# A change to a kernel

A Trainium2 kernel in raw Bass. Each change is traced through the code before it is run; then its result is given, and at the end why.

## The inputs

From the reference program:

~~~python
D_MODEL = 1024
BATCH = 1
SEQ = 256
DEPTH = 1
D_A = D_MODEL
K_A = 3
D_B = D_MODEL
K_B = 31
N_MEM = 256
N_HEADS = 4
HEAD_DIM = D_MODEL // N_HEADS
D_ATT = N_HEADS * HEAD_DIM
N_BRANCH = 3
D_FF = 2816
K_F = 3
EPS = 1e-6
IN_SPLITS = (3 * D_A, 3 * D_A + 2 * D_B, 3 * D_A + 2 * D_B + D_ATT)
D_IN = 3 * D_A + 2 * D_B + D_ATT + N_BRANCH * D_MODEL
DEPTH_2 = 2
GRID_W = 64
HEAD_DIM_2 = 64
Q_BLOCK = 128
ROPE_THETA = 10000.0
A_HEADS = 8
A_KV_HEADS = 2
B_HEADS = 8
B_Q_RANK = 384
B_KV_RANK = 256
B_NOPE = 64
B_ROPE = 32
B_V = 64
C_HEADS = 16
C_WIN_ROWS = 8
C_WIN_COLS = 16
D_FF_2 = 4 * D_MODEL
A_Q = A_HEADS * HEAD_DIM_2
A_KV = A_KV_HEADS * HEAD_DIM_2
EVEN_SPLITS = (A_Q, A_Q + A_KV, A_Q + 2 * A_KV, A_Q + 2 * A_KV + B_Q_RANK,
               A_Q + 2 * A_KV + B_Q_RANK + B_KV_RANK)
EVEN_IN = A_Q + 2 * A_KV + B_Q_RANK + B_KV_RANK + B_ROPE
MIX_WIDTH = A_HEADS * HEAD_DIM_2 + B_HEADS * B_V
C_WIDTH = C_HEADS * HEAD_DIM_2
N_EVEN = (DEPTH_2 + 1) // 2
def setup_inputs(seed=0):
    out = dict(first_inputs(seed))
    for name, value in second_inputs(seed + 1).items():
        if name != "x":
            out[name + "_2"] = value
    return out
def setup_inputs(seed=0):
    import zlib
    import numpy as np
    out = dict(_drawn_inputs(seed))
    spreads = {}
    factors = {'norm_mem_g': 8.0,
     'b_gate': 8.0,
     'conv_b_bias': 3.004,
     'ln_b_g': 6.469,
     'ln_b_b': 6.22,
     'norm_ffn_g': 3.825,
     'norm_mix_2': 3.0,
     'ev_a_q_norm_2': 8.0,
     'ev_a_k_norm_2': 8.0,
     'ev_b_q_norm_2': 8.0,
     'ev_b_kv_norm_2': 8.0,
     'od_rpb_2': 5.035}
    for name, (base, spread) in spreads.items():
        noise = np.random.default_rng([zlib.crc32(name.encode()), seed]).standard_normal(out[name].shape)
        drawn = base * np.exp(spread * noise) if base else spread * noise
        out[name] = __import__('jax').numpy.asarray(drawn.astype(out[name].dtype))
    for name, factor in factors.items():
        out[name] = (out[name] * factor).astype(out[name].dtype)
    return out
~~~

## The kernel

This version passes the check below. Parts that the changes do not touch are left out, as marked.

~~~python
import itertools
from contextlib import ExitStack
import concourse.bass as bass
from concourse import mybir
F32 = mybir.dt.float32
F32R = mybir.dt.float32r
ACT = mybir.ActivationFunctionType
ALU = mybir.AluOpType
AX = mybir.AxisListType
P = 128
S = 256
T = S // P
D = 1024
KD = D // P
# ... lines 15 to 17 left out
BW = 512
# ... lines 19 to 56 left out
PHASES = [
# ... lines 58 to 65 left out
    ("n_ffn2b", MID4), ("ffn2b", HIGH4),
# ... lines 67 to 75 left out
        for bank, n in used.items():
            count[bank] += n
    return uses
USES = earlier_bank_uses()
def fill_read(kind, c):
    n = B_FILLS.index(next(f for f in B_FILLS if f[1:] == (kind, c)))
# ... lines 82 to 88 left out
POW_NORMS = ["n_mix", "n_mem", "n_ffn", "fin1", "n_mix2a", "n_mix2b", "fin2"]
RESIDUAL_ORDER = ((0, 0), (1, 0), (0, 1), (1, 1))
FINAL_ORDER = ((0, 0), (0, 1), (1, 0), (1, 1))
NORMS = ["n_mix", "n_mem", "n_ffn", "fin1", "n_mix2a", "n_ffn2a", "n_mix2b", "n_ffn2b", "fin2"]
# ... lines 93 to 96 left out
def two_blocks(nc, d, out):
    with ExitStack() as ctx:
        def sb(name, shape, dt=F32):
            return ctx.enter_context(nc.sbuf_tensor(name, shape, dt))
        def sem(name):
            return ctx.enter_context(nc.semaphore(name))
# ... lines 103 to 109 left out
        x = sb("x", [P, T, D])
# ... lines 111 to 125 left out
        ps = ctx.enter_context(nc.psum_tensor("ps", [P, 8, BW], F32))
        ms, rr = stat[:, 18:36], stat[:, 36:54]
        ss = stat[:, 192:228].rearrange("p (n m) -> p n m", m=2)
        ln_v, ln_rs = stat[:, 228:230], stat[:, 230:232]
        sm = stat[:, 232:250]
        mhalf = stat[:, 54:74]
# ... lines 132 to 138 left out
        def bank(b, a=0, z=BW):
            return ps[:, b, a:z]
        mem_rows = merged[:, :].rearrange("p (t n) -> p t n", t=T)
        vec_rows = gates[0:NV, 0:D]
        cwf_rows = gates[0:FT, D:D + K_F * P]
# ... lines 144 to 161 left out
        gfin = merged[:, 0:1024]
        xn = gates[:, 1536:3584].rearrange("p (t n) -> p t n", t=T)
        xfin = gates[:, 2880:4928].rearrange("p (t n) -> p t n", t=T)
        dumped = (o_up, o_low)
# ... lines 166 to 170 left out
        bias = gates[:, 0:16 * 384].rearrange("p (h j k) -> p h j k", h=C_HEADS, j=6)
        prob = work[:, 512:2048].rearrange("p (b t n) -> p b t n", b=3, t=T)
        UNIT_Q, UNIT_K, UNIT_V, UNIT = 0, 512, 1024, 1536
        unit_hi, unit_lo = (q_hi, p_hi), (q_lo, p_lo)
        PT = slice(UNIT, UNIT + T * S)
        turned_rows = [misc[:, 1024 + 512 * n:1536 + 512 * n] for n in range(4)]
        bsc = misc[:, 0:1024].rearrange("p (b t n) -> p b t n", b=2, t=T)
        raw_in = [sem(f"raw_in{r}") for r in range(R)]
        hi_ready = sem("hi_ready")
        lo_ready = [sem(f"lo_ready{r}") for r in range(R)]
        slot_used = sem("slot_used")
        bank_read = [sem(f"bank_read{b}") for b in range(8)]
        mem_in, x_in, vec_in, cwf_in = sem("mem_in"), [sem(f"x_in{t}") for t in range(T)], sem("vec_in"), sem("cwf_in")
        gain_in, rope_in, rpb_in = sem("gain_in"), sem("rope_in"), sem("rpb_in")
        const_ready = sem("const_ready")
        vec_tr = sem("vec_tr")
        first_in, first_hi = [sem(f"first_in{n}") for n in range(3)], sem("first_hi")
        first_lo, first_lo_pool, first_rows = sem("first_lo"), sem("first_lo_pool"), sem("first_rows")
        norm_sq, norm_ms, norm_r = sem("norm_sq"), sem("norm_ms"), sem("norm_r")
        norm_xn, norm_tr, norm_hi = sem("norm_xn"), sem("norm_tr"), sem("norm_hi")
        glu, conv_tap, pool_tap = sem("glu"), sem("conv_tap"), sem("pool_tap")
        pool_mul = sem("pool_mul")
        ga_ready, ca_step, an_hi, an_lo = sem("ga_ready"), sem("ca_step"), sem("an_hi"), sem("an_lo")
        ln_mean, ln_ctr, ln_sq, ln_var = sem("ln_mean"), sem("ln_ctr"), sem("ln_sq"), sem("ln_var")
        ln_ms, ln_r, ln_z, ln_y, ln_hi, ln_lo = (sem("ln_ms"), sem("ln_r"), sem("ln_z"), sem("ln_y"),
                                                 sem("ln_hi"), sem("ln_lo"))
        mg, mg_hi, mg_lo = sem("mg"), sem("mg_hi"), sem("mg_lo")
        gate_half, gate_done = sem("gate_half"), sem("gate_done")
        at_s, at_nm, at_e = sem("at_s"), sem("at_nm"), sem("at_e")
        at_rs, at_p, at_t, at_h, at_v = sem("at_rs"), sem("at_p"), sem("at_t"), sem("at_h"), sem("at_v")
        at_q, qk_half, qk_rows, f2_sum, qk_hi, qk_lo, v_hi, v_lo = sem("at_q"), sem("qk_half"), sem("qk_rows"), sem("f2_sum"), sem("qk_hi"), sem("qk_lo"), sem("v_hi"), sem("v_lo")
        o_hi = sem("o_hi")
        f_y, f_c, f_s, f_u, f_hi, f_lo = sem("f_y"), sem("f_c"), sem("f_s"), sem("f_u"), sem("f_hi"), sem("f_lo")
        f2_rr, f_two, f_z, f_part = sem("f2_rr"), sem("f_two"), sem("f_z"), sem("f_part")
# ... lines 205 to 211 stand in the diff
        h_sq, h_ss, h_ms, h_r, h_n = sem("h_sq"), sem("h_ss"), sem("h_ms"), sem("h_r"), sem("h_n")
        l_sq, l_ms, l_r, l_x, l_lo, l_sum = sem("l_sq"), sem("l_ms"), sem("l_r"), sem("l_x"), sem("l_lo"), sem("l_sum")
        rope_g, rot_step, rot_done, kr_done, ukv_row = (sem("rope_g"), sem("rot_step"), sem("rot_done"), sem("kr_done"),
                                                        sem("ukv_row"))
        rope_a, rope_b, ev_tr, bias_step = sem("rope_a"), sem("rope_b"), sem("ev_tr"), sem("bias_step")
        f_half = sem("f_half")
        ukv_half = sem("ukv_half")
        out_done, values_first = sem("out_done"), sem("values_first")
        block = ctx.enter_context(nc.Block())
        def heads_mem():
            units = [dict(q=(qreg[:, BW * h:BW * h + BW], P, BW), k=(kreg[:, BW * h:BW * h + BW], P, BW),
                          v=v_tok[:, :, h * MEM_HD:(h + 1) * MEM_HD], rows=(slice(0, P),),
                          chunks=(((0, 0), (S, S)),)) for h in range(MEM_HEADS)]
            return units
        def heads_even():
            both = (slice(0, HD), slice(HD, P))
            units = [dict(q=(qT_a[:, S * c:S * c + S], P, S),
                          v=z[:, :, Z_V:Z_V + P].rearrange("p t (h n) -> p t h n", h=2), rows=both,
                          chunks=(((0, 0),), ((0, 0),))) for c in range(A_HEADS // 2)]
            for unit in units:
                unit["keys_there"] = True
            rows = (slice(0, B_QK),) * 2
            units += [dict(q=(kreg[0:B_QK, BW * c:BW * c + BW], B_QK, BW), k=(vreg[0:B_QK, BW * c:BW * c + BW], B_QK, BW),
                           v=kvb.rearrange("p t (h n) -> p t h n", h=B_HEADS)[:, :, 2 * c:2 * c + 2, HD:P], rows=rows,
                           chunks=(((0, 0),), ((S, S),))) for c in range(B_HEADS // 2)]
            return units
        def heads_odd():
            both = (slice(0, HD), slice(HD, P))
            units = [dict(q=(qreg[:, S * c:S * c + S], P, S), k=(kreg[:, S * c:S * c + S], P, S),
                          v=v_tok[:, :, P * c:P * c + P].rearrange("p t (h n) -> p t h n", h=2), rows=both,
                          chunks=(((0, 0),), ((0, 0),))) for c in range(C_HEADS // 2)]
            units[1]["beside_outputs"] = True
            return units
        ATT = {
# ... lines 246 to 281 left out
        def _(sp):
# ... lines 283 to 295 left out
            for n in range(4):
                first = raw[:, 0, BW * n:BW * n + BW].rearrange("p (k n) -> p k n", k=2)
                sp.dma_start(first, cols("w_in", 3 * D)[:, 2 * n:2 * n + 2, :]).then_inc(raw_in[0] if n == 3 else first_in[n], 16)
            for j, c0 in ((1, 4 * D), (2, 5 * D)):
                load(G_UGQ + j, cols("w_in", c0), KD)
            sp.dma_start(mem_rows, d["mem"].rearrange("(t p) n -> p t n", p=P)).then_inc(mem_in, 16)
            with sp.Fori(1, 4) as i:
                for j, c0 in enumerate((3 * D, 4 * D, 5 * D)):
# ... lines 304 to 306 left out
            for i in range(4):
                load(G_KV + 4 + i, d["w_kv"].rearrange("(k p) n -> p k n", p=P)[:, 2 * i:2 * i + 2, D:2 * D], 2)
            with sp.Fori(1, 5) as i:
                for j, c0 in enumerate((D, 2 * D, 0)):
                    load(G_CVB + j, cols("w_in", c0 - 256 + 256 * i), KD, i - 1)
            with sp.Fori(0, 4) as i:
                for j in range(3):
                    load(G_GATE + j, cols("w_in", (6 + j) * D + 256 * i), KD, i)
# ... lines 315 to 317 left out
            for i in range(4):
                load(G_WO + i, rows("w_o", 2 * i, 2), 2)
            load(G_FFN1, cols("w_up", 0), KD)
            load(G_FFN1 + 1, cols("w_up", D_FF), KD)
            with sp.Fori(0, FG - 1) as i:
                load(G_FFN1 + 2, cols("w_up", 256 * i + 256), KD, i)
                load(G_FFN1 + 3, cols("w_up", D_FF + 256 * i + 256), KD, i)
                load(G_FFN1 + 4, rows("w_down", 2 * i, 2), 2, i)
            load(G_EV - 1, rows("w_down", 2 * FG - 2, 2), 2)
            for i in range(4):
                load(G_EV + i, rows("ev_rows", 2 * i, 2), 2)
            for i in range(2):
                load(G_LAT + i, cols("ev_lat", 256 * i), KD)
            load(G_LAT + 2, d["ev_lat"].rearrange("(k p) n -> p k n", p=P)[:, :, 4 * P:5 * P], KD)
            load(G_UQ, rows("uq", 0, 2), 2)
            load(G_UQ + 1, rows("uq", 2, 1), 1)
            load(G_UKV, rows("ukv", 0, 2), 2)
            for i in range(4):
                load(G_EVO + i, rows("ev_w_out", 2 * i, 2), 2)
            def ffn2(g0, up, down):
                load(g0, cols(up, 0), KD)
                with sp.Fori(0, (FP - 1) // 3) as i:
                    for j in range(3):
                        load(g0 + 1 + 2 * j, cols(up, 768 * i + 256 * (j + 1)), KD, 2 * i)
                        load(g0 + 2 + 2 * j, rows(down, 6 * i + 2 * j, 2), 2, 2 * i)
                load(g0 + 2 * FP - 1, rows(down, 2 * FP - 2, 2), 2)
            ffn2(G_F2A, "up_a", "down_a")
            with sp.Fori(0, 2) as i:
                for j in range(3):
                    load(G_QK + j, cols("od_w_qkv", 768 * i + 256 * j), KD, i)
            for i in range(6, 8):
                load(G_QK + i, cols("od_w_qkv", 256 * i), KD)
            for i in range(4):
                load(G_V + i, d["od_w_qkv"].rearrange("(k p) n -> p k n", p=P)[:, 2 * i:2 * i + 2, 2 * D:3 * D], 2)
            for i in range(4):
# ... lines 353 to 359 stand in the diff
        @block.gpsimd
        def _(pool):
            pool.dma_start(cwf_rows.rearrange("c (k p) -> c k p", k=K_F),
                           d["conv_ffn_w"].rearrange("k (c p) -> c k p", p=P)).then_inc(cwf_in, 16)
            nc.gpsimd.memset(ident[:, :], 0.0).then_inc(const_ready, 1)
            nc.gpsimd.memset(mean_w[:, :], 1.0 / D)
            nc.gpsimd.memset(mhalf, -0.5)
            pool.wait_ge(const_ready, 1)
            nc.gpsimd.affine_select(out=ident[:, :], in_=ident[:, :], compare_op=ALU.not_equal, fill=1.0, base=0,
                                    pattern=[[-1, P]], channel_multiplier=1).then_inc(const_ready, 1)
            nc.gpsimd.memset(uglu[:, :, 0:K_B - 1], 0.0).then_inc(glu, 1)
            nc.gpsimd.memset(work[:, 1344:1860].rearrange("p (b n) -> p b n", b=2)[:, :, 0:K_A - 1],
                             0.0).then_inc(ca_step, 1)
            def inverse_root(name):
                n = NORMS.index(name)
                for c in range(T * n, T * n + T):
                    pool.wait_ge(norm_ms, c + 1)
                    nc.gpsimd.tensor_tensor(out=rr[:, c:c + 1], in0=ms[:, c:c + 1], in1=mhalf[:, 0:1],
                                            op=ALU.pow).then_inc(norm_r, 1)
            pool.wait_ge(ca_step, 1)
            def lower(places):
                for src, up, low in places:
                    last = nc.gpsimd.tensor_tensor(out=low, in0=src, in1=up.bitcast(F32), op=ALU.subtract)
                return last
            def lo_piece(g, n, i=0):
                if n == 0:
                    pool.wait_ge(hi_ready, g + 1 + R * i)
                part = slice(BW * n, BW * n + BW)
                last = nc.gpsimd.tensor_tensor(out=wlo[:, g % R, part], in0=raw[:, g % R, part],
                                               in1=whi[:, g % R, part].bitcast(F32), op=ALU.subtract)
                if n == 3:
                    last.then_inc(lo_ready[g % R], 1)
            def lo(g, i=0):
                pool.wait_ge(hi_ready, g + 1 + R * i)
                nc.gpsimd.tensor_tensor(out=wlo[:, g % R, :], in0=raw[:, g % R, :], in1=whi[:, g % R, :].bitcast(F32),
# ... lines 395 to 423 left out
            inverse_root("n_mix")
            for n in range(1, 4):
# ... lines 426 to 430 left out
                part = slice(BW * n, BW * n + BW)
                nc.gpsimd.tensor_tensor(out=wlo[:, 0, part], in0=raw[:, 0, part], in1=whi[:, 0, part].bitcast(F32),
                                        op=ALU.subtract).then_inc(lo_ready[0] if n == 3 else first_lo_pool, 1)
            inverse_root("n_mem")
# ... lines 435 to 458 left out
            nc.gpsimd.tensor_tensor(out=ln_rs, in0=ln_v, in1=mhalf[:, 0:2], op=ALU.pow).then_inc(ln_r, 1)
# ... lines 460 to 462 left out
            pool.dma_start(gfin, d["norm_final_g"].partition_broadcast(P)).then_inc(gain_in, 16)
# ... lines 464 to 467 left out
            inverse_root("n_ffn")
# ... lines 469 to 479 left out
                for n in range(4):
                    lo_piece(G_FFN1 + 4, n, i)
            lo(G_EV + 1)
            inverse_root("fin1")
            inverse_root("n_mix2a")
            pool.wait_ge(h_ms, 1)
            nc.gpsimd.tensor_tensor(out=hr, in0=hss, in1=mhalf, op=ALU.pow).then_inc(h_r, 1)
            for part in range(2):
                pool.wait_ge(l_ms, part + 1)
                nc.gpsimd.tensor_tensor(out=lat[:, 2 * part:2 * part + 2], in0=lat[:, 2 * part:2 * part + 2],
                                        in1=mhalf[:, 0:2], op=ALU.pow).then_inc(l_r, 1)
            woven_heads("att2")
            lo(G_F2A + 1)
            pool.wait_ge(at_v, 20)
            pool.dma_start(gfin, d["final_norm"].partition_broadcast(P)).then_inc(gain_in, 16)
            for half in range(2):
                src = bass.AP(d["rpb_rev"].tensor, (5 - half) * RPB_W + 15 - 63,
                              [[1, GRID_W], [RPB_H * RPB_W, C_HEADS], [1, 219]])
                pool.dma_start(rpb[64 * half:64 * half + 64], src).then_inc(rpb_in, 16)
            pool.wait_ge(rpb_in, 32)
            steps = 0
            for h in range(C_HEADS):
                rev = bass.AP(misc[:, :].tensor, h * 219 + 63, [[KD * UP + KD * S, P], [RPB_W, 6], [-1, 64]])
                nc.gpsimd.tensor_scalar(bias[:, h], rev, -1.0, None, ALU.mult).then_inc(bias_step, 1)
                steps += 1
                for c0, base, sign in ((0, 8, 1), (16, 7 - 16, -1)):
                    for half in range(2):
                        part = bias[64 * half:64 * half + 64, h, :, c0:c0 + 48]
                        pool.wait_ge(bias_step, steps)
                        nc.gpsimd.affine_select(out=part, in_=part, compare_op=ALU.is_ge, fill=FAR, base=base,
                                                pattern=[[0, 6], [sign, 48]], channel_multiplier=-sign)\
                            .then_inc(bias_step, 1)
                        steps += 1
                pool.wait_ge(bias_step, steps)
            lo(G_QK + 1)
# ... lines 515 to 521 stand in the diff
                if isinstance(i, int):
                    g, i = g + R * i, 0
                    if g >= G_END:
                        return
                act.wait_ge(raw_in[g % R], 16 * (g // R + 1) + 16 * i)
                if g >= R:
                    act.wait_ge(slot_used, g - R + 1 + R * i)
                nc.scalar.activation(whi[:, g % R, 0:n], raw[:, g % R, 0:n], ACT.Copy).then_inc(hi_ready, 1)
            def squares(name, src, ready=None):
                n = NORMS.index(name)
                for b in range(2 * T):
                    if ready:
                        ready(b)
                    t, m = b // 2, b % 2
                    half = slice(BW * m, BW * m + BW)
                    last = nc.scalar.activation(dumped[t][:, half], src[:, t, half], ACT.Square,
                                                accum_out=ss[:, T * n + t, m:m + 1])
                    if m:
                        last.then_inc(norm_sq, 1)
            def norm_upper(name, dst):
                m, b0 = TNORMS.index(name), NORM_BANK.get(name, 0)
                turns = name not in ("n_mix", "n_mem", "n_mix2a")
                for c in BY_TURNS if turns else range(KD):
                    act.wait_ge(norm_tr, 4 * m + c // 2 + 1)
                    if turns and c % 2:
                        act.wait_ge(norm_lo, KD // 2 * m + c // 2 + 1)
                    nc.scalar.activation(dst[:, c * S:(c + 1) * S], bank(b0 + c // 2, c % 2 * S, c % 2 * S + S), ACT.Copy,
                                         scale=gain(TGAIN[m], c)).then_inc(norm_hi, 1)
            def square_of_rows(name, t, m, dump=None):
                c = T * NORMS.index(name) + t
                half = slice(BW * m, BW * m + BW)
                rows = dumped[t][:, half] if dump is None else dump[:, D * t + BW * m:D * t + BW * m + BW]
                last = nc.scalar.activation(rows, x[:, t, half], ACT.Square, accum_out=ss[:, c, m:m + 1])
                if m:
                    last.then_inc(norm_sq, 1)
            def after_residual(phase, b0, stats, transposed, dump=None):
                for t, m in RESIDUAL_ORDER[:3]:
                    act.wait_ge(bank_read[b0 + t + 2 * m], USES[phase][b0 + t + 2 * m] + 1)
                    square_of_rows(stats, t, m, dump)
# ... lines 561 to 564 left out
                square_of_rows(stats, t, m, dump)
# ... lines 566 to 582 left out
            def hi_half(g, n):
# ... lines 584 to 586 left out
                half = slice(1024 * n, 1024 * n + 1024)
# ... lines 588 to 590 left out
            def exponentials(name, i):
                units, H, u0, n0, biased, k = ATT[name]
                act.wait_ge(at_nm, n0 + i + 1)
                for t in range(T):
                    scored = bank(S_BANK[name] + i % 2, t * S, t * S + S)
                    src = bsc[:, i % 2, t, :] if biased else scored
                    last = nc.scalar.activation(scored, src, ACT.Exp,
                                                bias=att_nmax[:, 2 * (i % 2) + t:2 * (i % 2) + t + 1],
                                                scale=-1.0 if biased else 1.0,
                                                accum_out=att_sum[:, 16 * t + i:16 * t + i + 1])
# ... lines 601 to 683 left out
            nc.scalar.activation(o_up[:, :], x[:, 0, :], ACT.Square, accum_out=sm[:, 0:1]).then_inc(norm_sq, 1)
            act.wait_ge(vec_tr, 1)
            nc.scalar.activation(vec[:, :], bank(0, 0, KD * NV), ACT.Copy).then_inc(bank_read[0], 1)
            act.wait_ge(norm_r, 1)
            nc.scalar.activation(xn[:, 0, :], x[:, 0, :], ACT.Copy, scale=rr[:, 0:1]).then_inc(first_rows, 1)
            act.wait_ge(bank_read[0], 1)
            for n in range(4):
                act.wait_ge(raw_in[0] if n == 3 else first_in[n], 16)
                part = slice(BW * n, BW * n + BW)
# ... lines 693 to 749 left out
            nc.scalar.activation(spare[:, 0:1], mhalf[:, 0:1], ACT.Exp)
# ... lines 751 to 762 left out
            nc.scalar.activation(ln_sqs, conv, ACT.Square).then_inc(ln_sq, 1)
# ... lines 764 to 774 left out
            nc.scalar.activation(spare[:, 1:2], mhalf[:, 0:1], ACT.Silu)
# ... lines 776 to 836 left out
            def last_group():
# ... lines 838 to 846 left out
                for h in range(2):
                    act.wait_ge(f_z, 2 * n + 2 + h)
                    at = slice(S * h, S * h + S)
# ... lines 850 to 863 left out
            for t in range(T):
                act.wait_ge(fin_g, t + 1)
                nc.scalar.activation(work[:, D * t:D * t + D], xfin[:, t, :], ACT.Square,
                                     accum_out=ss[:, T * NORMS.index("n_mix2a") + t, 0:1]).then_inc(norm_sq, 1)
# ... lines 868 to 875 left out
            for t in range(T):
                for m in range(2):
                    act.wait_ge(bank_read[4 + 2 * t + m], USES["ev_in"][4 + 2 * t + m] + 1)
                nc.scalar.activation(h_sqs[:, t, :], z[:, t, 0:Z_V], ACT.Square).then_inc(h_sq, 1)
# ... lines 880 to 882 left out
            for j, tiles in enumerate(((0, 1), (2, 3), (4,))):
# ... lines 884 to 886 left out
                for c in tiles:
                    nc.scalar.activation(l_sqs[:, S * c:S * c + S], bank(j, S * (c % 2), S * (c % 2) + S),
                                         ACT.Square).then_inc(l_sq, 1)
                hi(G_UQ + j, 0, (2 * B_HEADS * B_QK, B_HEADS * B_QK, SLOT)[j])
            nc.scalar.activation(stat[:, 258:259], mhalf[:, 0:1], ACT.Exp)
# ... lines 892 to 907 left out
            def latent_keys_values(t):
# ... lines 909 to 913 left out
                for m in range(2):
                    b = UKV_BANKS[t][m]
                    rows = bank(b).rearrange("p (h n) -> p h n", h=4)
                    for part, a, e in ((kf[:, t, 4 * B_QK * m:4 * B_QK * m + 4 * B_QK], 0, B_NOPE),
                                       (qreg[:, D * t + BW * m:D * t + BW * m + BW], HD, P)):
# ... lines 919 to 939 left out
                with act.Fori(0, (FP - 4) // 6 - 1) as i:
                    three(1 + 2 * i, 0)
                    three(2 + 2 * i, 1)
                three((FP - 1) // 3 - 2, 0)
                three((FP - 1) // 3 - 1, 1)
            ffn2(0, G_F2A)
            after_residual("ffn2a", 4, "n_mix2b", "n_mix2b")
            hi(G_QK + 2)
            rows_of_roots("rb_qk", 4)
            for i in range(8):
                act.wait_ge(slot_used, G_QK + i + 1)
                if i > 1:
                    act.wait_ge(bank_read[2 * (i % 2)], USES["qk"][2 * (i % 2)] + i // 2)
                second_halves(work[:, BW * (i % 2):BW * (i % 2) + BW], i % 2).then_inc(qk_half, 1)
                hi(G_QK + i + 3)
            act.wait_ge(qk_rows, 8)
            queries_keys("att3", 0)
            hi(G_V + 3)
            queries_keys("att3", 1)
            hi(G_V + 4)
            def values_out(m):
                r0 = T * NORMS.index("n_mix2b")
                act.wait_ge(norm_r, T * POW_NORMS.index("n_mix2b") + T)
                for t in range(T):
                    b = 2 * t + m
                    nc.scalar.activation(v_tok[:, t, BW * m:BW * m + BW], bank(4 + b), ACT.Copy,
                                         scale=rr[:, r0 + t:r0 + t + 1]).then_inc(bank_read[4 + b], 1)
            woven_heads("att3", values_out)
            after_residual("od_out", 4, "n_ffn2b", "n_ffn2b", kreg)
            hi(G_ODO + 6)
            ffn2(1, G_F2B)
            n = NORMS.index("fin2")
            def scaled_rows(t, part):
                act.wait_ge(norm_r, T * POW_NORMS.index("fin2") + t + 1)
# ... lines 974 to 984 stand in the diff
        def _(dve):
            def lo(g, i=0, n=SLOT):
                if isinstance(i, int):
                    g, i = g + R * i, 0
                    if g >= G_END:
                        return
                dve.wait_ge(hi_ready, g + 1 + R * i)
                nc.vector.tensor_tensor(wlo[:, g % R, 0:n], raw[:, g % R, 0:n], whi[:, g % R, 0:n].bitcast(F32),
                                        ALU.subtract).then_inc(lo_ready[g % R], 1)
            def mean_square(n, t):
                c = T * n + t
                dve.wait_ge(norm_sq, c + 1)
                nc.vector.tensor_tensor(sm[:, c:c + 1], ss[:, c, 0:1], ss[:, c, 1:2], ALU.add).then_inc(norm_sum, 1)
                dve.wait_ge(norm_sum, c + 1 - T)
                nc.vector.tensor_scalar(ms[:, c:c + 1], sm[:, c:c + 1], 1.0 / D, EPS, ALU.mult,
                                        ALU.add).then_inc(norm_ms, 1)
            def normalise(name, src, with_stats=True):
                n, m = NORMS.index(name), TNORMS.index(name)
                for t in range(T):
                    if with_stats:
                        mean_square(n, t)
                for t in range(T):
                    dve.wait_ge(norm_r, T * POW_NORMS.index(name) + t + 1)
                    nc.vector.tensor_scalar(xn[:, t, :], src[:, t, :], rr[:, T * n + t:T * n + t + 1], None,
                                            ALU.mult).then_inc(norm_xn, 1)
            def norm_lower(name, hi_part, lo_part):
                m, b0 = TNORMS.index(name), NORM_BANK.get(name, 0)
                turns = name not in ("n_mix", "n_mem", "n_mix2a")
                for n, c in enumerate(BY_TURNS if turns else range(KD)):
                    dve.wait_ge(norm_hi, KD * m + (n + 1 if turns else c // 2 * 2 + 2))
                    nc.vector.scalar_tensor_tensor(
                        out=lo_part[:, c * S:(c + 1) * S], in0=bank(b0 + c // 2, c % 2 * S, c % 2 * S + S),
                        scalar=gain(TGAIN[m], c), in1=hi_part[:, c * S:(c + 1) * S].bitcast(F32),
                        op0=ALU.mult, op1=ALU.subtract).then_inc(bank_read[b0 + c // 2] if c % 2 else norm_lo, 1)
            def residual(k, b0, g_next, squared_root=None):
                for n, (t, m) in enumerate(RESIDUAL_ORDER):
# ... lines 1021 to 1027 left out
                    else:
                        c = T * NORMS.index(squared_root) + t
                        nc.vector.scalar_tensor_tensor(out=rows, in0=bank(b), scalar=rr[:, c:c + 1], in1=rows,
                                                       op0=ALU.mult, op1=ALU.add).then_inc(bank_read[b], 1)
            def mean_squares(name):
                for t in range(T):
                    mean_square(NORMS.index(name), t)
            def squared_roots(name):
                c = T * NORMS.index(name)
                mean_squares(name)
                dve.wait_ge(norm_ms, c + T)
                nc.vector.reciprocal(rr[:, c:c + T], ms[:, c:c + T]).then_inc(f2_rr, 1)
            def roots_beside(name):
                c = T * NORMS.index(name)
                for t in range(T):
                    dve.wait_ge(norm_r, T * POW_NORMS.index(name) + t + 1)
                    last = nc.vector.tensor_scalar(rb_diag[:, P * t:P * t + P], ident[:, :], rr[:, c + t:c + t + 1],
                                                   float(D), ALU.mult, ALU.mult)
                last.then_inc(rb_dg, 1)
            def maxima(name, i):
# ... lines 1048 to 1050 left out
                pair = slice(2 * (i % 2), 2 * (i % 2) + 2)
                if biased:
                    for t in range(T):
                        last = nc.vector.tensor_tensor_reduce(
# ... lines 1055 to 1057 left out
                            accum_out=att_nmax[:, 2 * (i % 2) + t:2 * (i % 2) + t + 1])
# ... lines 1059 to 1076 left out
            def memory_output_lower(u):
                upper, low = (o_up, o_low) if u < 2 else (p_hi, p_lo)
                part = slice(BW * (u % 2), BW * (u % 2) + BW)
# ... lines 1080 to 1082 left out
            def lo_half(g, n):
                if n == 0:
                    dve.wait_ge(hi_ready, g + 1)
                part = slice(1024 * n, 1024 * n + 1024)
# ... lines 1087 to 1090 left out
            def woven_heads(name):
                def output_lower(u):
                    at = slice(S * (u % 4), S * (u % 4) + S)
# ... lines 1094 to 1138 left out
            def first_mean_square(t):
                dve.wait_ge(norm_sq, t + 1)
                nc.vector.tensor_scalar(ms[:, t:t + 1], sm[:, t:t + 1], 1.0 / D, EPS, ALU.mult, ALU.add).then_inc(norm_ms, 1)
            first_mean_square(0)
            dve.wait_ge(x_in[1], 16)
            nc.vector.tensor_tensor_reduce(out=o_low[:, :], in0=x[:, 1, :], in1=x[:, 1, :], scale=1.0, scalar=0.0, op0=ALU.mult,
                                           op1=ALU.add, accum_out=sm[:, 1:2]).then_inc(norm_sq, 1)
# ... lines 1146 to 1150 left out
            dve.wait_ge(norm_r, 2)
            nc.vector.tensor_scalar(xn[:, 1, :], x[:, 1, :], rr[:, 1:2], None, ALU.mult).then_inc(norm_xn, 2)
# ... lines 1153 to 1306 left out
            for t in range(T):
                last = nc.vector.tensor_scalar(ln_diag[:, P * t:P * t + P], ident[:, :], ln_rs[:, t:t + 1],
                                               float(D), ALU.mult, ALU.mult)
# ... lines 1310 to 1329 left out
            def during_att_out(i):
                if i:
                    lo(G_ATT + 3 + i)
                if i < 2:
                    dve.wait_ge(ln_hi, i + 1)
                    half = slice(1024 * i, 1024 * (i + 1))
# ... lines 1336 to 1403 left out
            def last_group():
# ... lines 1405 to 1409 left out
                for h in range(2):
                    dve.wait_ge(f_two, n + 1 + h)
                    at = slice(S * h, S * h + S)
# ... lines 1413 to 1434 left out
                def lower_half(h):
                    dve.wait_ge(f_hi, FG + h)
                    at = slice(BW + S * h, BW + S * h + S)
# ... lines 1438 to 1454 left out
            for t in range(T):
                nc.vector.tensor_tensor(xfin[:, t, :], x[:, t, :], gfin, ALU.mult).then_inc(fin_g, 1)
            lo(G_EV + 3, 0, 2 * EV_ROWS)
            f0, e0 = T * NORMS.index("fin1"), T * NORMS.index("n_mix2a")
            dve.wait_ge(norm_r, T * POW_NORMS.index("fin1") + T)
            dve.wait_ge(norm_sq, e0 + T)
            for t in range(T):
                nc.vector.scalar_tensor_tensor(out=sm[:, e0 + t:e0 + t + 1], in0=ss[:, e0 + t, 0:1],
                                               scalar=rr[:, f0 + t:f0 + t + 1], in1=rr[:, f0 + t:f0 + t + 1],
                                               op0=ALU.mult, op1=ALU.mult).then_inc(norm_sum, 1)
            for t in range(T):
                dve.wait_ge(norm_sum, e0 + t + 1 - T)
                nc.vector.tensor_scalar(ms[:, e0 + t:e0 + t + 1], sm[:, e0 + t:e0 + t + 1], 1.0 / D, EPS, ALU.mult,
                                        ALU.add).then_inc(norm_ms, 1)
            for t in range(T):
                nc.vector.tensor_scalar(x[:, t, :], xfin[:, t, :], rr[:, f0 + t:f0 + t + 1], None,
                                        ALU.mult).then_inc(fin_x, 1)
            lo(G_LAT)
            dve.wait_ge(norm_r, T * POW_NORMS.index("n_mix2a") + T)
            nc.vector.tensor_tensor(rho, rr[:, f0:f0 + T], rr[:, e0:e0 + T], ALU.mult).then_inc(rho_in, 1)
# ... lines 1475 to 1482 left out
            def turned(part, nh, width, table, one, two, sums, done):
# ... lines 1484 to 1492 left out
                last.then_inc(done, 1)
# ... lines 1494 to 1527 left out
            def latent_mean_square(part, rank):
                dve.wait_ge(l_sum, part + 1)
                both = lat[:, 2 * part:2 * part + 2]
                nc.vector.scalar_tensor_tensor(out=both, in0=bank(7, 2 * part, 2 * part + 2), scalar=float(D) / rank,
# ... lines 1532 to 1564 left out
            keys_at, queries_at = slice(UNIT_K, UNIT_K + S), slice(UNIT_Q, UNIT_Q + S)
# ... lines 1566 to 1570 left out
            for half, done in enumerate((ukv_half, lo_ready[G_UKV % R])):
                if half == 0:
                    dve.wait_ge(hi_ready, G_UKV + 1)
                part = slice(D * half, D * half + D)
                nc.vector.tensor_tensor(wlo[:, G_UKV % R, part], raw[:, G_UKV % R, part],
                                        whi[:, G_UKV % R, part].bitcast(F32), ALU.subtract).then_inc(done, 1)
# ... lines 1577 to 1615 left out
                        group(k, 1 + j, (1 + j) % 3, g0 + 1 + 2 * j, i, (pb + j) % 2, last and j == 2)
                        if not (last and j == 2):
                            lo(g0 + 5 + 2 * j, 2 * i)
                three(0, 1)
                with dve.Fori(0, (FP - 4) // 6 - 1) as i:
                    three(1 + 2 * i, 0)
                    three(2 + 2 * i, 1)
                three((FP - 1) // 3 - 2, 0)
                three((FP - 1) // 3 - 1, 1, True)
            ffn2(0, G_F2A)
            dve.wait_ge(f2_rr, 1)
            residual(3, 4, G_QK, "n_ffn2a")
            norm_lower("n_mix2b", p_hi, p_lo)
            mean_squares("n_mix2b")
            roots_beside("n_mix2b")
            lo(G_QK + 2)
            dve.wait_ge(bank_read[4], USES["rb_qk"][4] + 1)
            beside = rb.unsqueeze(1).to_broadcast([P, 2, S])
            for i in range(8):
                dve.wait_ge(slot_used, G_QK + i + 1)
                part = (qreg if i < 4 else kreg)[:, BW * (i % 4):BW * (i % 4) + BW]
                dve.wait_ge(qk_half, i + 1)
                two_halves(part, work[:, BW * (i % 2):BW * (i % 2) + BW], i % 2).then_inc(bank_read[2 * (i % 2)], 1)
                dve.wait_ge(bank_read[2 * (i % 2)], USES["qk"][2 * (i % 2)] + i // 2 + 1)
                halves = part.rearrange("p (h n) -> p h n", h=2)
                nc.vector.scalar_tensor_tensor(out=halves, in0=halves, scalar=-(HD ** -0.5) if i < 4 else 1.0,
                                               in1=beside, op0=ALU.mult, op1=ALU.mult).then_inc(qk_rows, 1)
                lo(G_QK + i + 3)
            lo(G_V + 3)
            woven_heads("att3")
            residual(4, 4, G_ODO + 4)
            norm_lower("n_ffn2b", p_hi, p_lo)
            squared_roots("n_ffn2b")
            lo(G_ODO + 6)
            ffn2(1, G_F2B)
            dve.wait_ge(f2_rr, 2)
            n, root = T * NORMS.index("fin2"), T * NORMS.index("n_ffn2b")
            dve.wait_ge(gain_in, 32)
            def summed(i, t, m):
                if i < 3:
                    dve.wait_ge(rows_done, 3 * 5 + i + 1)
# ... lines 1657 to 1668 stand in the diff
            for i, (t, m) in enumerate(FINAL_ORDER):
                if i == 2:
                    mean_square(NORMS.index("fin2"), 0)
# ... lines 1672 to 1679 stand in the diff
            dve.wait_ge(fin_y, 4)
            scaled_half(1, slice(0, BW))
        @block.tensor
        def _(pe):
            def three_passes(dst, w_at, x_at, weights_first, first, last):
                (wh, wl), (xh, xl) = w_at, x_at
                for n, (w, a) in enumerate(((wh, xh), (wh, xl), (wl, xh))):
                    lhs, rhs = (w, a) if weights_first else (a, w)
                    ins = nc.tensor.matmul(dst, lhs, rhs, start=first and n == 0, stop=last and n == 2)
                return ins
            def to_channels(g, b, pair, i=0, after=None, low=0):
                if g or after != "n_mix":
                    pe.wait_ge(lo_ready[g % R], g // R + 1 + i)
                r = g % R
                for h in range(2):
                    for k in range(KD):
                        if after == "n_mix" and h == 0 and k % 2 == 0:
                            done, n = ((first_lo, 1), (first_lo_pool, 1), (first_lo_pool, 2), (lo_ready[0], 1))[k // 2]
                            pe.wait_ge(done, n)
                        if after and h == 0:
                            if after not in TNORMS:
                                free(low + k // 2, USES[after][low + k // 2] + 1)
                            elif k % 2 == 0:
                                pe.wait_ge(norm_lo, KD // 2 * TNORMS.index(after) + k // 2 + 1)
                            else:
                                b1 = NORM_BANK.get(after, 0) + k // 2
                                free(b1, USES[after][b1] + 1)
                        at = slice(256 * k + P * h, 256 * k + P * h + P)
                        ins = three_passes(bank(b, S * h, S * h + S), (whi[:, r, at], wlo[:, r, at]),
                                           [a[:, S * k:S * k + S] for a in pair], True, k == 0, k == KD - 1)
                ins.then_inc(slot_used, 1)
            def to_channels_wide(g, pb, i=0, after=None, halved=None):
                r = g % R
                if after:
                    pe.wait_ge(lo_ready[r], g // R + 1 + i)
                else:
                    pe.wait_ge(hi_ready, g + 1 + R * i)
                def upper(h, k):
                    at = slice(256 * k + P * h, 256 * k + P * h + P)
                    return nc.tensor.matmul(bank(2 * pb + h), whi[:, r, at], p_parts[:, :, S * k:S * k + S],
                                            start=k == 0, stop=False)
                def lower(h, k):
                    at = slice(256 * k + P * h, 256 * k + P * h + P)
                    return nc.tensor.matmul(bank(2 * pb + h, 0, S), wlo[:, r, at], p_hi[:, S * k:S * k + S],
                                            start=False, stop=k == KD - 1)
                if after:
                    for k in BY_TURNS:
                        if k % 2 == 0:
                            pe.wait_ge(norm_lo, KD // 2 * TNORMS.index(after) + k // 2 + 1)
# ... lines 1729 to 1748 left out
            def to_residual(g, pair, k0, b0, first, last, i=0, order=RESIDUAL_ORDER):
                pe.wait_ge(lo_ready[g % R], g // R + 1 + i)
                r = g % R
                for t, m in order:
                    for k in range(2):
                        at, c0 = S * (k0 + k) + P * t, D * k + BW * m
# ... lines 1755 to 1774 left out
            def transpose_norm(name):
                m, b0 = TNORMS.index(name), NORM_BANK.get(name, 0)
# ... lines 1777 to 1886 left out
            def woven_heads(name):
# ... lines 1888 to 1903 left out
                def half_of_output(u, half):
                    g = OUT[name] + u // 2
                    r, at0 = g % R, D * (u % 2)
# ... lines 1907 to 1990 left out
            def half_of_a_out(n):
# ... lines 1992 to 1998 left out
                for k in range(KD):
                    at = slice(256 * k + P * h, 256 * k + P * h + P)
# ... lines 2001 to 2051 left out
            for i in range(4):
# ... lines 2053 to 2055 left out
                for h in range(2):
                    for k in range(KD):
# ... lines 2058 to 2060 left out
                        at = slice(256 * k + P * h, 256 * k + P * h + P)
# ... lines 2062 to 2101 left out
            for m, k in ((0, 0), (0, 1), (1, 0), (1, 1)):
                pe.wait_ge(f_lo, FG + k)
                for t in range(T):
                    at, c0 = S * (2 + k) + P * t, D * k + BW * m
# ... lines 2106 to 2110 left out
            for k in range(KD):
                if k % 2 == 0:
                    pe.wait_ge(norm_lo, KD // 2 * TNORMS.index("n_mix2a") + k // 2 + 1)
# ... lines 2114 to 2133 left out
            for k in range(KD):
                at = slice(P * k, P * k + P)
# ... lines 2136 to 2178 left out
            for t in range(T):
                for k in range(2):
# ... lines 2181 to 2184 left out
                    for m in range(2):
                        b, c0 = UKV_BANKS[t][m], D * k + BW * m
# ... lines 2187 to 2197 left out
            def ffn2(phase, k, g0, after):
# ... lines 2199 to 2212 left out
                to_residual(g0 + 2 * FP - 1, q_pair, 0, 4, False, True, 0, FINAL_ORDER if k else RESIDUAL_ORDER)
# ... lines 2214 to 2230 left out
            for m in range(2):
                for t in range(T):
                    for k in range(2):
                        at, c0 = S * (6 + k) + P * t, D * k + BW * m
# ... lines 2235 to 2239 left out
            ffn2("ffn2b", 1, G_F2B, "n_ffn2b")
# ... lines 2241 to 2251 left out
def kernel(**inputs):
# ... lines 2253 to 2256 left out
    rows = [a["conv_b_w"][0], a["conv_a_w"][0], a["norm_mix_g"], a["norm_mem_g"], a["b_gate"].reshape(3, D),
            a["conv_b_bias"], a["ln_b_g"], a["ln_b_b"], a["norm_ffn_g"], a["norm_mix_2"], a["norm_ffn_2"],
            np.concatenate([a["ev_b_q_norm_2"][0], a["ev_b_kv_norm_2"][0],
                            np.zeros(D - B_Q_RANK - B_KV_RANK, np.float32)])[None],
            a["norm_final_g"][None], np.zeros((1, D), np.float32)]
    ev_out = a["ev_w_out_2"][0]
    by_pair = ev_out[:A_HEADS * HD].reshape(A_KV, A_HEADS // A_KV, HD, D).transpose(1, 0, 2, 3)
    data = {
# ... lines 2265 to 2273 left out
        "ev_w_out": np.concatenate([by_pair.reshape(A_HEADS * HD, D), ev_out[A_HEADS * HD:]], axis=0), "od_w_qkv": a["od_w_qkv_2"][0], "od_w_out": a["od_w_out_2"][0],
# ... lines 2275 to 2281 left out
    out = nc.dram_tensor("out", [S, D], F32, kind="ExternalOutput").ap()
    two_blocks(nc, aps, out)
    r = run(nc, [{"in_" + k: v for k, v in data.items()}], core_ids=[0])
    return r.results[0]["out"].reshape(1, S, D)
~~~

## The check

Each version is built for the chip and then run in the instruction-level simulator with its race detector on. The run must end, and the outputs must be finite and agree with the reference within bounds. A version can fail by a data race, a semaphore race, a deadlock, NaN or inf, wrong values, a read of memory that it has not written, or a refusal by the build. The simulator fills memory that was never written with NaN and refuses most reads of bytes that still belong to an earlier tile. The race detector takes semaphore waits and drains, with what follows from them, as order. Queue order serves between TensorE's matmuls and transposes, except in the row-tile case below; on another engine it does not order a compute instruction's write after an earlier compute instruction's read, whatever the distance. It also counts as data races, when nothing orders them, two engines on one PSUM bank and 32-partition quadrant, reads included; two matmuls from different row tiles of one tiling mode into one bank and quadrant; and two Pool instructions in which different Q7 cores both read or both write the same 16 partitions, the cores being counted from each operand's start partition. A wait on an engine's compute instruction covers its earlier compute instructions. Most reads of SBUF or PSUM bytes last written under another tensor's name are refused, padding included.

## Change 1, to the kernel above

~~~diff
--- before.py
+++ after.py
@@ -205,7 +205,7 @@
         f2_r, f2_sq, f2_hi, f2_lo = sem("f2_r"), sem("f2_sq"), sem("f2_hi"), sem("f2_lo")
         fin_x, rows_done = sem("fin_x"), sem("rows_done")
         norm_lo, rb_dg, rb_mm, rb_in = sem("norm_lo"), sem("rb_dg"), sem("rb_mm"), sem("rb_in")
-        fin_y, fin_act, fin_dve = sem("fin_y"), sem("fin_act"), sem("fin_dve")
+        fin_y, fin_act, fin_dve, fin_pool = sem("fin_y"), sem("fin_act"), sem("fin_dve"), sem("fin_pool")
         fin_g, rho_in, vec_fin = sem("fin_g"), sem("rho_in"), sem("vec_fin")
         norm_sum, ln_dg, ln_bc = sem("norm_sum"), sem("ln_dg"), sem("ln_bc")
         ln_tot, ln_sqtot = sem("ln_tot"), sem("ln_sqtot")
@@ -353,7 +353,7 @@
                 load(G_ODO + i, rows("od_w_out", 2 * i, 2), 2)
             ffn2(G_F2B, "up_b", "down_b")
             out_v = out.rearrange("(t p) n -> p t n", p=P)
-            for done, n, t, part in ((fin_act, 1, 0, slice(0, BW)), (fin_dve, 1, 0, slice(BW, D)), (fin_dve, 2, 1, slice(0, BW)), (fin_act, 2, 1, slice(BW, D))):
+            for done, n, t, part in ((fin_pool, 1, 0, slice(BW, D)), (fin_act, 1, 0, slice(0, BW)), (fin_dve, 1, 1, slice(0, BW)), (fin_act, 2, 1, slice(BW, D))):
                 sp.wait_ge(done, n)
                 sp.dma_start(out_v[:, t, part], x[:, t, part]).then_inc(out_done, 16)
             sp.wait_ge(out_done, 16 * 4)
@@ -515,7 +515,15 @@
             inverse_root("n_mix2b")
             woven_heads("att3")
             lo(G_F2B + 1)
-            inverse_root("fin2")
+            n = T * NORMS.index("fin2")
+            for t in range(T):
+                pool.wait_ge(norm_ms, n + t + 1)
+                nc.gpsimd.tensor_tensor(out=rr[:, n + t:n + t + 1], in0=ms[:, n + t:n + t + 1], in1=mhalf[:, 0:1],
+                                        op=ALU.pow).then_inc(norm_r, 1)
+                if t == 0:
+                    pool.wait_ge(norm_r, T * POW_NORMS.index("fin2") + 1)
+                    pool.wait_ge(fin_y, 2)
+                    nc.gpsimd.tensor_scalar(x[:, 0, BW:D], xfin[:, 0, BW:D], rr[:, n:n + 1], None, ALU.mult).then_inc(fin_pool, 1)
         @block.scalar
         def _(act):
             def hi(g, i=0, n=SLOT):
@@ -974,11 +982,14 @@
                 nc.scalar.activation(x[:, t, part], xfin[:, t, part], ACT.Copy,
                                      scale=rr[:, T * n + t:T * n + t + 1]).then_inc(fin_act, 1)
             for t, m in FINAL_ORDER:
-                if (t, m) == FINAL_ORDER[2]:
-                    act.wait_ge(fin_y, 1)
-                    scaled_rows(0, slice(0, BW))
-                act.wait_ge(bank_read[4 + t + 2 * m], USES["ffn2b"][4 + t + 2 * m] + 1)
-                square_of_rows("fin2", t, m)
+                b = 4 + t + 2 * m
+                act.wait_ge(bank_read[b], USES["ffn2b"][b] + 1)
+                last = nc.scalar.activation(dumped[t][:, BW * m:BW * m + BW], bank(b), ACT.Square,
+                                            accum_out=ss[:, T * n + t, m:m + 1])
+                if m:
+                    last.then_inc(norm_sq, 1)
+            act.wait_ge(fin_y, 1)
+            scaled_rows(0, slice(0, BW))
             act.wait_ge(fin_y, 4)
             scaled_rows(1, slice(BW, D))
         @block.vector
@@ -1657,12 +1668,12 @@
                 else:
                     dve.wait_ge(slot_used, G_END)
                 part, b = slice(BW * m, BW * m + BW), 4 + t + 2 * m
-                nc.vector.scalar_tensor_tensor(out=x[:, t, part], in0=bank(b), scalar=rr[:, root + t:root + t + 1],
+                nc.vector.scalar_tensor_tensor(out=bank(b), in0=bank(b), scalar=rr[:, root + t:root + t + 1],
                                                in1=x[:, t, part], op0=ALU.mult, op1=ALU.add).then_inc(bank_read[b], 1)
             def times_gain(t, m):
                 part, b = slice(BW * m, BW * m + BW), 4 + t + 2 * m
                 dve.wait_ge(bank_read[b], USES["ffn2b"][b] + 1)
-                nc.vector.tensor_tensor(xfin[:, t, part], x[:, t, part], gfin[:, part], ALU.mult).then_inc(fin_y, 1)
+                nc.vector.tensor_tensor(xfin[:, t, part], bank(b), gfin[:, part], ALU.mult).then_inc(fin_y, 1)
             def scaled_half(t, part):
                 dve.wait_ge(norm_r, T * POW_NORMS.index("fin2") + t + 1)
                 nc.vector.tensor_scalar(x[:, t, part], xfin[:, t, part], rr[:, n + t:n + t + 1], None, ALU.mult).then_inc(fin_dve, 1)
@@ -1672,8 +1683,6 @@
                 summed(i, t, m)
                 if i < 2:
                     times_gain(t, m)
-            dve.wait_ge(fin_y, 2)
-            scaled_half(0, slice(BW, D))
             times_gain(*FINAL_ORDER[2])
             mean_square(NORMS.index("fin2"), 1)
             times_gain(*FINAL_ORDER[3])
~~~

### Trace

1. Hunks in diff order.
 - Semaphores: `fin_pool` is added beside `fin_y`, `fin_act`, `fin_dve`.
 - SP output loop: four stores now wait on `fin_pool` 1, `fin_act` 1, `fin_dve` 1, `fin_act` 2, and read quarters of `x`.
 - Pool: `inverse_root("fin2")` is unrolled, and a `tensor_scalar` from `xfin[:, 0, BW:D]` to `x[:, 0, BW:D]` is added.
 - ACT: Square now reads `bank(b)` instead of `x`. `scaled_rows(0, ...)` moves after all four squares.
 - DVE `summed`: the result goes to `bank(b)` in place instead of `x`.
 - DVE `times_gain`: reads `bank(b)` instead of `x`.
 - DVE loop: the wait `fin_y` 2 and `scaled_half(0, slice(BW, D))` are removed.

2. Do the stores still find their counts? `fin_act` is raised by `scaled_rows(0, slice(0, BW))` and then by `scaled_rows(1, slice(BW, D))`, giving 1 and 2. `fin_dve` is raised only by the last `scaled_half(1, slice(0, BW))`, giving 1. `fin_pool` is raised once. Quarters: (0, BW:D) Pool, (0, 0:BW) ACT, (1, 0:BW) DVE, (1, BW:D) ACT. Each store names the quarter its semaphore covers, and `out_done` still totals 64.

3. Is the Pool pow count right? `NORMS.index("fin2")` is 8 and T is 2, so n = 16 and the columns are 16 and 17. The waits on `norm_ms` are 17 and 18, as `inverse_root` would give with `c + 1`. `POW_NORMS.index("fin2")` is 6, so the wait is `norm_r` >= 13, which is the value the first pow itself reaches. That wait stands between the pow and the Pool read of `rr[:, 16:17]`, so the scalar is ordered.

4. Pool operands: `xfin`, `rr` and `x` all lie in SBUF, so the Trainium skill's ban on GpSimd touching PSUM is not met. `xfin[:, 0, BW:D]` is written by the second `times_gain`, which raises `fin_y` to 2, and Pool waits for 2. Is the write to `x[:, 0, BW:D]` ordered after its last reader? That reader is `summed(1, 0, 1)` with `in1=x[:, t, part]`. It precedes the second `times_gain` on DVE, and the wait on `fin_y` 2 covers earlier DVE instructions. ACT no longer reads `x` here. This place closes.

5. ACT write to `x[:, 0, 0:BW]`: `fin_y` 1 follows `summed(0, 0, 0)`, the reader of those bytes, and `scaled_rows` also waits for `norm_r` 13. The late `scaled_rows(1, slice(BW, D))` waits for `fin_y` 4, which follows `summed(3, 1, 1)`. DVE's own `scaled_half(1, slice(0, BW))` also comes after `dve.wait_ge(fin_y, 4)`. All closed.

6. Could the moved `scaled_rows(0, ...)` form a cycle? The four squares need only `bank_read` of banks 4, 6, 5, 7, raised by the four `summed`. DVE's `mean_square(8, 0)` at i = 2 needs `norm_sq` 17, raised by the ACT square (0, 1), which needs `bank_read[6]` from i = 1. Neither of the first two squares waits for anything after that. `mean_square(8, 1)` needs `norm_sq` 18 from the square (1, 1), which needs `bank_read[7]` from `summed(3)`, issued earlier on DVE. Progress is possible everywhere.

7. `summed` operands: `out=bank(b)` and `in0=bank(b)` are F32 in PSUM, `in1` is SBUF. One PSUM tensor input and a 4-byte output are legal. `times_gain` has `in0=bank(b)` in PSUM and `gfin` in SBUF, also legal. TensorE's writes to the bank come first, by `rows_done` or `slot_used` `G_END`.

8. Now the banks. Run i = 0, (t, m) = (0, 0), b = 4. `summed` ends with `.then_inc(bank_read[b], 1)`. DVE then waits `dve.wait_ge(bank_read[b], USES["ffn2b"][b] + 1)` and runs `tensor_tensor(xfin[:, t, part], bank(b), gfin[:, part], ...)`, reading bank 4 on all 128 partitions. ACT waits `act.wait_ge(bank_read[b], USES["ffn2b"][b] + 1)` and runs `activation(dumped[t][...], bank(b), ACT.Square, ...)`, reading bank 4 on all 128 partitions.

9. Does anything order those two reads? Both wait on the same increment. `times_gain` raises `fin_y`, but ACT first waits on `fin_y` after all four squares. The square (0, 0) raises nothing, because `then_inc(norm_sq, 1)` is under `if m`; DVE first waits for `norm_sq` 17 at i = 2, after `times_gain(0, 0)` and `times_gain(0, 1)` have been issued. So neither read precedes the other, and both become ready at the same moment. The Trainium skill's PSUM page says that ScalarE-read with VectorE-read on one bank and quadrant collides, raises `PSUM_COLLISION` and mostly returns wrong data. The check counts it as a data race, reads included.

10. Middle trip i = 1, b = 6: the same pair, `times_gain(0, 1)` against the square (0, 1), with nothing between. Trip i = 2, b = 5: `summed(2)` raises `bank_read[5]`, and `times_gain(*FINAL_ORDER[2])` is issued after `summed(3)` but before `mean_square(8, 1)`, so the square (1, 0) is again unordered with it. Last trip, b = 7: `times_gain(1, 1)` comes after `mean_square(8, 1)`, whose wait on `norm_sq` 18 follows the square (1, 1), so bank 7 is ordered. Three banks of four are exposed.

11. Before the change ACT and DVE shared only `x` in SBUF here, where two reads do no harm; the move to PSUM is what makes the pair conflict.

12. Forecast: numbering, counts, operand legality and progress all hold. The fault met first is the unordered ScalarE and VectorE read of PSUM bank 4, repeated on banks 6 and 5. It depends only on absent order in printed lines, so the race detector should report a PSUM bank conflict.

Verdict before the run: it fails with a data race (chance of passing: 4 in 100).

### Result

The version failed with a data race.

~~~text
PsumBankConflict: PSUM bank conflict (core 0): Activation READ(ps) and the earlier DVE READ(ps) both use PSUM bank 4, partitions 0-31, and nothing orders them: the earlier instruction is DVE instruction #1058 and engine Activation is only synchronized with DVE instructions through #1057.
Prior Instruction I-4776 : DVE TensorTensor wait:S[bank_read4]>=28 out=[dt.float32@gates_set+2880:[[6144, 128], [1, 512]]] in=[dt.float32@ps_set+2048:[[4096, 128], [1, 512]], dt.float32@merged_set:[[2048, 128], [1, 512]]] op=AluOpType.mult  update:S[fin_y]++1
Current Instruction I-2818 : ACT Activation wait:S[bank_read4]>=28 out=[dt.float32r@o_up_set:[[1024, 128], [1, 512]], dt.float32@stat_set+224:[[260, 128], [1, 1]]] in=[dt.float32@ps_set+2048:[[4096, 128], [1, 512]], 0, 1, 0] func=ActivationFunctionType.Square 
~~~

## Trying a fix

Step 9 found this fault: instruction #1058 is `times_gain(0, 0)`, one past the `summed` at #1057 that ACT's `bank_read4` >= 28 covers. Step 10 adds banks 6 and 5. The first three squares need `fin_y` 1, 2, 3; bank 7 is already ordered by `norm_sq` 18.

~~~diff
--- before.py
+++ after.py
@@ -982,6 +982,8 @@
                 nc.scalar.activation(x[:, t, part], xfin[:, t, part], ACT.Copy,
                                      scale=rr[:, T * n + t:T * n + t + 1]).then_inc(fin_act, 1)
-            for t, m in FINAL_ORDER:
+            for i, (t, m) in enumerate(FINAL_ORDER):
                 b = 4 + t + 2 * m
+                if i < 3:
+                    act.wait_ge(fin_y, i + 1)
                 act.wait_ge(bank_read[b], USES["ffn2b"][b] + 1)
                 last = nc.scalar.activation(dumped[t][:, BW * m:BW * m + BW], bank(b), ACT.Square,
~~~

Each of the first three squares now follows the gain product that reads its bank, and the fourth still precedes its own. The new risk is a cycle. `mean_square` for t = 0 comes after `fin_y` 2, and the one for t = 1 comes after `fin_y` 3, so neither blocks an increment that ACT needs. A wait for 4 would have closed a cycle and is absent. What remains is a fault elsewhere hidden by the first, in the Pool write or in a left-out line. Chance of passing: 90 in 100.

The patched version passed the check.

The run confirms that `fin_y` 1, 2 and 3 order the reads of banks 4, 6 and 5, and that the waits close no cycle; the patched version was not run on a chip. The patch cures the fault and keeps the whole change. It gives up the overlap of the first three squares with their gain products, which a shared bank forbids. The `bank_read` waits of those squares, and the later `fin_y` 1 wait, become redundant. The words "neither blocks an increment that ACT needs" above are too wide: `mean_square` for t = 0 stands before the `fin_y` 3 increment on DVE, and the third square needs that increment. It closes no cycle, because its `norm_sq` 17 needs only the first two squares, which need no more than `fin_y` 2.

## Why change 1 failed

The check's text and the Trainium skill's PSUM page give the rule: ScalarE and VectorE must not access one bank and 32-partition quadrant unordered, reads included. Before the change both read `x` in SBUF, where two reads do not conflict. A chip would be harmed too: the page reports that overlapping reads of one bank by these engines raise `PSUM_COLLISION` and mostly return wrong data.

The trace in hindsight. Steps 8 and 9 decided it, and the message agrees with them: its `in=` offset of 2048 is 4 × 512, so bank 4. Step 10's account of banks 6, 5 and 7 holds by the code; no run tested any of those banks alone.

Step 11 is false in "shared only `x` in SBUF here": ACT's `scaled_rows` also read `xfin`, which DVE writes, and both engines read `rr`. Its conclusion about the two reads of `x` stands.

Step 7's order after the TensorE writes rests partly on left-out TensorE lines. The failing run settled the bank 4 doubt only. The patched version's pass, which includes the Pool half, the store counts and the moved `scaled_rows`, bears out steps 2 to 7 for the check, though no run tested those hunks alone.

To carry over. When a result shared by ScalarE and VectorE readers is moved from SBUF into PSUM, check that any two of their reads that share a bank and a 32-partition quadrant are ordered with each other, since both waiting on the producer's increment does not order them.
